# A change to a kernel

A Trainium2 kernel in Tile. Each change is traced through the code before it is run; then its result is given, and at the end why.

## The inputs

From the reference program:

~~~python
D_MODEL = 1024
BATCH = 1
SEQ = 1024
DEPTH = 1
GRID_W = 64
N_HEADS = 8
N_KV_HEADS = 2
HEAD_DIM = 64
ROPE_THETA = 10000.0
Q_BLOCK = 128
SSD_D_INNER = 1024
SSD_HEAD_DIM = 64
SSD_N_HEADS = SSD_D_INNER // SSD_HEAD_DIM
SSD_GROUPS = 2
SSD_HEADS_PER_GROUP = SSD_N_HEADS // SSD_GROUPS
SSD_D_STATE = 128
SSD_CONV_W = 5
SSD_CHUNK = 128
PEER_HEADS = 8
PEER_N_KEYS = 128
PEER_N_EXPERTS = PEER_N_KEYS * PEER_N_KEYS
PEER_D_QUERY = 256
PEER_D_HALF = PEER_D_QUERY // 2
PEER_TOPK = 16
PEER_TOKEN_BLOCK = 128
N_BRANCH = 2
EPS = 1e-6
ATT_Q_W = N_HEADS * HEAD_DIM
ATT_KV_W = N_KV_HEADS * HEAD_DIM
SSD_XBC_W = SSD_D_INNER + 2 * SSD_GROUPS * SSD_D_STATE
GATE_W = N_BRANCH * D_MODEL
IN_W = ATT_Q_W + 2 * ATT_KV_W + SSD_D_INNER + SSD_XBC_W + 2 * SSD_N_HEADS + GATE_W
kernel_name = 'hybrid_gqa_ssd_peer_encoder_block'
~~~

The reference program's inputs, by name, type and shape:

~~~text
x: float32 [1, 1024, 1024]
c: float32 [1, 1024]
ada_w: float32 [1, 1024, 6144]
ada_b: float32 [1, 6144]
norm1_w: float32 [1, 1024]
w_in: float32 [1, 1024, 5408]
q_gain: float32 [1, 64]
k_gain: float32 [1, 64]
conv_w: float32 [1, 5, 1536]
conv_b: float32 [1, 1536]
dt_bias_f: float32 [1, 16]
dt_bias_b: float32 [1, 16]
a_log_f: float32 [1, 16]
a_log_b: float32 [1, 16]
d_skip: float32 [1, 16]
ssd_norm_w: float32 [1, 1024]
w_attn_up: float32 [1, 512, 1024]
w_ssd_up: float32 [1, 1024, 1024]
w_out: float32 [1, 1024, 1024]
norm2_w: float32 [1, 1024]
peer_w_query: float32 [1, 1024, 2048]
peer_keys1: float32 [1, 8, 128, 128]
peer_keys2: float32 [1, 8, 128, 128]
peer_u: float32 [1, 16384, 1024]
peer_v: float32 [1, 16384, 1024]
final_norm_w: float32 [1024]
~~~

## The kernel

This version passes the check below. Parts that the changes do not touch are left out, as marked.

~~~python
from collections import deque
from contextlib import ExitStack
import numpy as np
import concourse.bass as bass
import concourse.tile as tile
from concourse import mybir
from concourse._compat import with_exitstack
F32 = mybir.dt.float32
FR = mybir.dt.float32r
BF = mybir.dt.bfloat16
I32 = mybir.dt.int32
U32 = mybir.dt.uint32
AF = mybir.ActivationFunctionType
OP = mybir.AluOpType
AX = mybir.AxisListType
PSUM = bass.MemoryType.PSUM
D = 1024
S = 1024
TB = 384
NT = S // 128
NB = -(-TB // 128)
TA = S - TB
TQ = NB * 128
NJ = -(-TA // 512)
W2 = TA // NJ
CUTS = [(0, TQ)] + [(TQ + j * W2, W2) for j in range(NJ)]
EPS = 1e-6
NEG = -3.0e38
EG = 3
NPARK = 72
BSTEP = 3
FSTEP = 2
NROW = 9
VG = 4
ROUTE = 2.3
QPOOL = 2
RSTEPS = 18
LEAD = 0.0
GTB = 1
PB = 7
NGA = 4
GB = 6
RDVE = 1
HOLD = 8
NAT = 8
DGET = 1.6
DLOAD = 1.6
WR = 3
NW = 1
KEEP = 4
SB = 3
NSTG = 2
WH = 2
WL = 2
VB = 3
M0 = 2
TBLK = max(w for w in range(4, 65, 4) if TA % w == 0)
C_ADAB, C_N1, C_N2, C_FN, C_SN, C_CW, C_CB, C_DS, C_QG, C_KG = 0, 48, 56, 64, 72, 80, 140, 152, 160, 161
N_COLS = 162
K_ID, K_SEL, K_ONE, K_FOLD, N_KA = 0, 128, 640, 768, 832
K_BSEL, K_QSEL, N_KN, K_HSEL, K_U, K_L, K_GT, K_LT, N_KB = 0, 32, 544, 544, 1568, 1696, 1824, 1952, 2080
K_IO, K_I50, N_KR = 0, 128, 178
PARKED = [c for c in range(128) if (c + 1) * NPARK // 128 > c * NPARK // 128]
PAIRS = [(a, b) for a in range(16) for b in range(16) if (a + 1) * (b + 1) <= 16]
LENS = [16 // (a + 1) for a in range(16)]
STARTS = [sum(LENS[:a]) for a in range(16)]
NCAND = len(PAIRS)
# ... lines 68 to 87 left out
    kr = np.zeros((128, N_KR), np.float32)
# ... lines 89 to 91 left out
def rope_tables():
    inv = (np.float32(10000.0) ** (-np.arange(0, 32, 2, dtype=np.float32) / np.float32(32))).astype(np.float32)
    t = np.arange(S)
    row, col = (t // 64).astype(np.float32), (t % 64).astype(np.float32)
    tab = np.zeros((2, 128, S), np.float32)
    for p in range(128):
        d = p % 64
        ang = (row if d < 32 else col) * inv[d % 16]
        tab[0, p] = np.cos(ang)
        tab[1, p] = np.sin(ang) * (-1.0 if d % 32 < 16 else 1.0)
    return tab
@with_exitstack
def block(ctx, tc, A, out, dbg=None):
    nc = tc.nc
    dbg = dbg or {}
    V, ACT, PE, POOL = nc.vector, nc.scalar, nc.tensor, nc.gpsimd
    RSPLIT = [None, (V, POOL), (V, V)][RDVE]
    def dump(name, i, ap):
        if name in dbg:
            nc.sync.dma_start(dbg[name][i], ap)
    def pool(name, side="left", space=None):
        kw = {"space": space} if space is not None else {"side": side}
        return tc.alloc_tile_pool(name=name, bufs=1, reuse_waits="tile", **kw)
    dram = ctx.enter_context(tc.tile_pool(name="dram", bufs=1, space=bass.MemoryType.DRAM))
    const = ctx.enter_context(tc.tile_pool(name="const", bufs=1))
    ka = const.tile([128, N_KA], F32, name="ka")
    nc.sync.dma_start(ka, A["ka"])
    cols = const.tile([128, N_COLS], F32, name="cols")
    nc.sync.dma_start(cols, A["cols"])
    rows = const.tile([128, 64], F32, name="rows")
    nc.sync.dma_start(rows, A["rows"].to_broadcast([128, 64]))
    mod = const.tile([128, 48], F32, name="mod")
    A1 = const.tile([128, 8], F32, name="A1")
    A2 = const.tile([128, 8], F32, name="A2")
    ident = ka[:, K_ID:K_ID + 128]
    one = ka[:, K_ONE:K_ONE + 128]
    def scratch(shape, name):
        return dram.tile(shape, F32, name=name)
# ... lines 130 to 139 left out
    def manual(*engines):
        m = tc.manual_schedule(engines={getattr(mybir.EngineType, e) for e in engines})
        m.__enter__()
        return lambda: m.__exit__(None, None, None)
    def f32(t):
        return t.bitcast(F32)
    def v2(ap):
        return ap.rearrange("p (s w) -> p s w", s=2)
    def split(src, hi, lo, eng=None):
        ACT.copy(hi, src)
        (eng or POOL).tensor_tensor(lo, src, f32(hi), op=OP.subtract)
    wp = pool("wp")
    def weights(src, kd, eng=None):
        hi = wp.tile([128, 8, 128], FR, name="wh", bufs=WH)
        lo = wp.tile([128, 8, 128], FR, name="wl", bufs=WL)
        for k in range(0, kd, 4):
            raw = wp.tile([128, 4, 128], F32, name="wr", bufs=WR)
            nc.sync.dma_start(raw, src[:, k:k + 4])
            split(raw, hi[:, k:k + 4], lo[:, k:k + 4], eng and eng[k // 4])
        return hi, lo
    def mm3(o, w, x, first, last):
        (wh, wl), (xh, xl) = w, x
        PE.matmul(o, lhsT=wh, rhs=xh, start=first, stop=False)
        PE.matmul(o, lhsT=wh, rhs=xl, start=False, stop=False)
        PE.matmul(o, lhsT=wl, rhs=xh, start=False, stop=last)
    def sums(sq, acc, n, first, last, sel=None):
        q = n // 4
        for i in range(4):
            PE.matmul(acc[32 * i:32 * i + 32, :q], lhsT=one[:, 0:32] if sel is None else sel,
                      rhs=sq[:, i * q:(i + 1) * q], start=first, stop=last)
    def rstd(p, acc, n, scale, bufs=1):
        q = n // 4
        t, r, w = (p.tile([128, q], F32, name=f"rstd{i}_{q}", bufs=bufs) for i in range(3))
        V.tensor_scalar(t, acc[:, :q], scale, EPS, op0=OP.mult, op1=OP.add)
        ACT.activation(r, t, AF.Sqrt)
        V.reciprocal(r, r)
        for _ in range(2):
            V.tensor_tensor(w, r, r, op=OP.mult)
            V.scalar_tensor_tensor(w, w, -0.5, t, op0=OP.mult, op1=OP.mult)
            V.scalar_tensor_tensor(r, w, 1.5, r, op0=OP.add, op1=OP.mult)
        return r
    def rbcast(o, rs, n, sel=None):
        q = n // 4
        w = n if n <= 512 else n // 2
        for i in range(4):
            s, at = divmod(i * q, w)
            dst = o[:, s, at:at + q] if n > 512 else o[:, at:at + q]
            PE.matmul(dst, lhsT=(ka[:, K_SEL + 128 * i:K_SEL + 128 * (i + 1)] if sel is None else sel[:, 128 * i:128 * (i + 1)]),
                      rhs=rs, start=True, stop=True, skip_group_check=True)
        return o if n > 512 else o[:, :n]
    psA = pool("psA", space=PSUM)
    def P2():
        return psA.tile([128, 2, 512], F32, name="pa", bufs=3)
    def P1():
        return psA.tile([128, 512], F32, name="pb", bufs=2)
    hp = pool("hp", "right")
    hh = hp.tile([128, 8, S], FR, name="hh")
    hl = hp.tile([128, 8, S], FR, name="hl")
    p0 = pool("p0")
    def ada(i0, i1, new, cs):
        for i in range(i0, i1):
            at = new()
            nc.sync.dma_start(at, A["adaT"][i])
            V.scalar_tensor_tensor(at, at, 1.0, cs, op0=OP.mult, op1=OP.mult, accum_out=mod[:, i:i + 1])
        V.tensor_add(mod[:, i0:i1], mod[:, i0:i1], cols[:, C_ADAB + i0:C_ADAB + i1])
    def condition(cs):
        nc.sync.dma_start(cs, A["cv"].to_broadcast([128, D]))
        ACT.activation(cs, cs, AF.Silu)
        return cs
    def at_tile():
        return p0.tile([128, D], F32, name="at", bufs=NAT)
    done = manual("DVE", "Pool", "Activation")
    cs = condition(p0.tile([128, D], F32, name="cs"))
    def shift_scale(m):
        ada(m, m + 1, at_tile, cs)
        ada(8 + m, 9 + m, at_tile, cs)
        V.scalar_tensor_tensor(A1[:, m:m + 1], mod[:, 8 + m:9 + m], 1.0, cols[:, C_N1 + m:C_N1 + m + 1], op0=OP.add, op1=OP.mult)
    for m in range(2):
        shift_scale(m)
    xt = p0.tile([128, 8, S], F32, name="xt")
    for m in range(8):
        nc.sync.dma_start(xt[:, m], A["xT"][:, m])
    FIRST = (4, 0, 1)
    acc = P1()
    for m in range(8):
        sq = p0.tile([128, S], F32, name="sq", bufs=2)
        ACT.activation(sq, xt[:, m], AF.Square)
        sums(sq, acc, S, m == 0, m == 7)
    raws = [p0.tile([128, 8, 128], F32, name="w3r", bufs=2) for _ in range(2)]
# ... lines 229 to 232 left out
    for raw in raws:
        W3.append([p0.tile([128, 8, 128], FR, name=n, bufs=2) for n in ("w3h", "w3l")])
        split(raw, *W3[-1])
    rb = p0.tile([128, S], F32, name="rb")
# ... lines 237 to 244 left out
        for (wh, wl), o in zip(W3, O3):
# ... lines 246 to 252 left out
    def w_in(m, dest):
        wh, wl = weights(A["wi"][m], 8)
        for j in range(2):
            o = dest(j)
            for kd in range(8):
                js = slice(j * 512, (j + 1) * 512)
                mm3(o, (wh[:, kd], wl[:, kd]), (hh[:, kd, js], hl[:, kd, js]), kd == 0, kd == 7)
            yield j, o
    pq = pool("pq", "right")
    qs = [pq.tile([128, S], FR, name=f"qs{h}") for h in range(8)]
    kh = [pq.tile([128, S], FR, name=f"kh{h}") for h in range(2)]
    kl = [pq.tile([128, S], FR, name=f"kl{h}") for h in range(2)]
    vs = pq.tile([128, 8, 2, 2, 64], FR, name="vs")
    pr = pool("pr")
    kb = pr.tile([128, N_KN], F32, name="kb")
    nc.sync.dma_start(kb, A["kb"][:, :N_KN])
    cos = pr.tile([128, S], F32, name="cos")
    sin = pr.tile([128, S], F32, name="sin")
    nc.sync.dma_start(cos, A["rope"][0])
    nc.sync.dma_start(sin, A["rope"][1])
    def raw_tile(m):
        raw = pr.tile([128, S], F32, name="raw", bufs=5)
        o = P2()
        for j, oj in w_in(m, lambda j: o[:, j]):
            ACT.copy(raw[:, j * 512:(j + 1) * 512], oj)
        return raw
    def norms(m, raw):
        sq = pr.tile([128, S], F32, name="sq")
        ACT.activation(sq, raw, AF.Square)
        acc = P1()
        sums(sq, acc, S, True, True, kb[:, K_BSEL:K_BSEL + 32])
        return m, raw, rstd(pr, acc, S, 1.0 / 64, 3)
    def values_of(raw):
        o = P2()
        for b in range(8):
            PE.transpose(o[:, b // 4, (b % 4) * 128:(b % 4 + 1) * 128], raw[:, b * 128:(b + 1) * 128], ident)
        ov = o.rearrange("p s (b k d) -> p (s b) k d", b=4, k=2)
        ACT.copy(vs[:, :, :, 0, :], ov)
        V.tensor_tensor(vs[:, :, :, 1, :], ov, f32(vs)[:, :, :, 0, :], op=OP.subtract)
    def heads(m, raw, r):
        rb = rbcast(P2(), r, S, kb[:, K_QSEL:K_QSEL + 512])
        g = cols[:, C_KG:C_KG + 1] if m == 4 else cols[:, C_QG:C_QG + 1]
        V.scalar_tensor_tensor(v2(raw), v2(raw), g, rb, op0=OP.mult, op1=OP.mult)
        sw = pr.tile([128, S], F32, name="sw")
        V.stream_shuffle(sw, raw, list(range(16, 32)) + list(range(16)))
        POOL.tensor_tensor(raw, raw, cos, op=OP.mult)
        V.tensor_tensor(sw, sw, sin, op=OP.mult)
        V.tensor_tensor(raw, raw, sw, op=OP.add)
# ... lines 301 to 316 left out
    for m, o in zip(FIRST, O3):
        raw = pr.tile([128, S], F32, name="raw", bufs=5)
# ... lines 319 to 337 left out
    dr = drp.tile([32, S], F32, name="dr")
    pc = pool("pc")
    half = pc.tile([128, 12], F32, name="half")
    V.tensor_scalar(half, cols[:, C_CB:C_CB + 12], 0.5, None, op0=OP.mult)
    def conv_tiles():
        for m in (8, 9, 10, 11, 12, 0, 1, 2, 3, 4, 5, 6, 7):
            if m == 12:
                for j, o in w_in(18, lambda j: psB.tile([128, 512], F32, name="w", bufs=1)):
# ... lines 346 to 348 left out
            pad = pc.tile([128, S + 4], F32, name="pad")
            POOL.memset(pad[:, 0:2], 0.0)
            POOL.memset(pad[:, S + 2:S + 4], 0.0)
            for j, o in w_in(6 + m, lambda j: psB.tile([128, 512], F32, name="w", bufs=1)):
                ACT.copy(pad[:, 2 + j * 512:2 + (j + 1) * 512], o)
            cv = pc.tile([128, S], F32, name="cv", bufs=2)
# ... lines 355 to 360 left out
            th = pc.tile([128, S], F32, name="th")
# ... lines 362 to 366 left out
    def probabilities(g, qb):
        for r in range(4):
            h = 4 * g + r
            o = psB.tile([128, 2, 512], F32, name="s", bufs=2)
# ... lines 371 to 374 left out
            st = pt.tile([128, 4], F32, name="st", bufs=6)
            V.tensor_reduce(st[:, 0:1], o, axis=AX.XY, op=OP.max)
            V.tensor_scalar(st[:, 1:2], st[:, 0:1], -0.125, None, op0=OP.mult)
            p = pt.tile([128, S], F32, name="p", bufs=PB)
# ... lines 379 to 382 left out
    def values(g, qb, P):
        oo = psB.tile([128, 512], F32, name="oo")
        def halves_of(sb):
            tp = psB.tile([128, 512], F32, name="tp", bufs=2)
            for r in range(4):
                PE.transpose(tp[:, r * 128:(r + 1) * 128], P[r][:, sb * 128:(sb + 1) * 128], ident)
            th = pt.tile([128, 512], FR, name="th", bufs=2)
            tl = pt.tile([128, 512], FR, name="tl", bufs=2)
            split(tp, th, tl, V)
            return th, tl
# ... lines 393 to 399 left out
        low = pt.tile([64, 512], F32, name="low")
        ACT.copy(low, oo[64:128, :])
        at = pt.tile([128, 2, 128], F32, name="at")
# ... lines 403 to 406 left out
    def gate_tiles():
        for m in range(24 - NGA, 24):
            t = pc.tile([128, S], F32, name="cv", bufs=2)
            for j, o in w_in(19 + m, lambda j: psB.tile([128, 512], F32, name="w", bufs=1)):
                ACT.copy(t[:, j * 512:(j + 1) * 512], o)
            nc.sync.dma_start(g_d[m - 8], t)
            yield
    def columns():
        yield from conv_tiles()
        yield from gate_tiles()
    conv = columns()
    vals = iter(())
    for g in range(2):
        for qb in range(8):
            P = []
# ... lines 422 to 429 left out
    for _ in vals:
        pass
    for _ in conv:
# ... lines 433 to 439 left out
    def C2():
        return psC.tile([128, 2, 512], F32, name="pa", bufs=2)
    def C1():
        return psC.tile([128, 512], F32, name="pb", bufs=4 - NW)
    kbp = pool("kbp")
    kb = kbp.tile([128, N_KB], F32, name="kb")
# ... lines 446 to 448 left out
    mr = kbp.tile([128, 2, 128], FR, name="mr")
    dtp = pool("dtp")
    av = dtp.tile([128, 8, 32], F32, name="av")
    avh = dtp.tile([128, 8, 32], FR, name="avh")
    avl = dtp.tile([128, 8, 32], FR, name="avl")
    dt = dtp.tile([128, 8, 32], F32, name="dt")
    dd = dtp.tile([128, 8, 32], F32, name="dd")
    tot = dtp.tile([128, 8, 32], F32, name="tot")
    ysum = dtp.tile([128, S // 4], F32, name="ysum")
# ... lines 458 to 460 left out
    def W1():
        return spare[0]() if spare else psC.tile([128, 512], F32, name="w", bufs=NW)
    part1 = []
    def fill():
        for m in range(24 - NGA):
            for j, o in w_in(19 + m, lambda j: W1()):
                t = ss.tile([128, 512], F32, name="zg", bufs=2)
# ... lines 468 to 477 left out
        am = p.tile([128, 8, S], FR, name="am")
        la1.append(p)
        la1.append(part1)
        for m in range(4):
            for j in range(2):
                js = slice(j * 512, (j + 1) * 512)
                t = p.tile([128, 512], F32, name="gt", bufs=3)
                nc.sync.dma_start(t, att_d[:, m, js])
                split(t, am[:, m, js], am[:, 4 + m, js], V)
        for m in range(8):
            wh, wl = weights(A["wau"][m], 4)
            part1.append(p.tile([128, S], F32, name="mh", bufs=8))
            for j in range(2):
                js = slice(j * 512, (j + 1) * 512)
                gt = p.tile([128, 512], F32, name="gt", bufs=3)
# ... lines 493 to 501 left out
    def step(k):
        nonlocal steps
        for _ in range(min(k, steps - KEEP)):
            steps -= 1
            next(filler, None)
    def discretize():
# ... lines 508 to 511 left out
        w5 = wd.tile([128, 5, 8, 32], F32, name="w5")
# ... lines 513 to 517 left out
        V.tensor_scalar(s_, e_, 2.0, None, op0=OP.add)
        V.reciprocal(s_, s_)
        V.tensor_tensor(s_, s_, e_, op=OP.mult)
        V.tensor_tensor(q_, s_, s_, op=OP.mult)
# ... lines 522 to 524 left out
        V.scalar_tensor_tensor(p_, p_, 1.0, s_, op0=OP.add, op1=OP.mult)
        V.tensor_scalar(vv, vv, 0.0, None, op0=OP.max)
        V.scalar_tensor_tensor(dt, p_, 2.0, vv, op0=OP.mult, op1=OP.add)
        ea = wd.tile([128, 32], F32, name="ea")
# ... lines 529 to 540 left out
        V.tensor_tensor(dd, dd, dt, op=OP.mult)
# ... lines 542 to 546 left out
    def tokens(c):
        cl = slice(c * 128, (c + 1) * 128)
        xc = ss.tile([128, 12, 128], F32, name="xc", bufs=2)
        nc.sync.dma_start(xc, xs_d[:, :, cl])
        o = C2()
        for m in range(8):
            PE.transpose(o[:, m // 4, (m % 4) * 128:(m % 4 + 1) * 128], xc[:, m], ident)
        xk = ss.tile([128, D], F32, name="xk")
        ACT.copy(v2(xk), o)
        return xc, xk
    def states(c, d, xc, xk):
# ... lines 558 to 560 left out
        bk = ss.tile([128, 256], F32, name="bk")
        ACT.copy(bk, o[:, :256])
        xd = ss.tile([128, D], F32, name="xd")
# ... lines 564 to 569 left out
    def advance(src, o, c, d):
        dst = ss.tile([128, D], F32, name="St", bufs=2)
        if src is None:
            ACT.copy(v2(dst), o)
            return dst
        t = ss.tile([128, D], F32, name="adv")
        V.tensor_tensor(t.rearrange("p (h d) -> p h d", h=16), src.rearrange("p (h d) -> p h d", h=16),
                        tot[:, c, 16 * d:16 * d + 16].unsqueeze(2).to_broadcast([128, 16, 64]), op=OP.mult)
        V.tensor_tensor(v2(dst), o, v2(t), op=OP.add)
        return dst
    def outputs(c, xc, xk, Sf):
# ... lines 581 to 585 left out
        cb = ss.tile([128, 2, 2, 128], F32, name="cb")
# ... lines 587 to 592 left out
        dec = ss.tile([16, 2, 128], F32, name="dec")
        ACT.activation(dec, o[0:16, :256].rearrange("p (d l) -> p d l", d=2), AF.Exp)
        Sb = None
        if c < 7:
            Sb = ss.tile([128, D], F32, name="Sb")
# ... lines 598 to 600 left out
        for g in range(2):
            R = []
            for d, msk in ((0, mU), (1, mL)):
                for nm, src in (("h", avh), ("l", avl)):
                    r = ss.tile([128, 8, 128], FR, name=f"r{d}{nm}")
# ... lines 606 to 613 left out
            E = ss.tile([128, 8, 128], F32, name="E")
            ACT.activation(E.rearrange("p (s h) l -> p s (h l)", s=2), o, AF.Exp)
            M = ss.tile([128, 8, 128], F32, name="M", bufs=2)
# ... lines 617 to 633 left out
            de = ss.tile([128, 2, 512], F32, name="de", bufs=2)
# ... lines 635 to 643 left out
            yt = ss.tile([128, 4, 128], F32, name="yt", bufs=2)
# ... lines 645 to 651 left out
            zt = ss.tile([128, 4, 128], F32, name="zt")
# ... lines 653 to 664 left out
    def cl_(c):
        return slice(c * 128, (c + 1) * 128)
# ... lines 667 to 683 left out
    def P2():
        return psD.tile([128, 2, 512], F32, name="pa", bufs=2)
    def P1():
        return psD.tile([128, 512], F32, name="pb", bufs=4)
    def flat(ap):
        return ap.rearrange("p s w -> p (s w)")
    spare.append(P1)
    r = rstd(dtp, ysum, S, 1.0 / D)
    for _ in range(KEEP // 2):
        next(filler, None)
    rb = flat(rbcast(P2(), r, S))
# ... lines 695 to 699 left out
    bx = bp.tile([128, NB, 128], F32, name="bx")
    bidx = bp.tile([128, NB, 128], I32, name="bidx")
    bg = bp.tile([128, NB, 128], F32, name="bg")
# ... lines 703 to 706 left out
    def firsts(nm, dt):
        return [la.tile([128, TQ], dt, name="b" + nm, bufs=8) for _ in range(8)]
    def others(nm, dt):
        return [hx.tile([128, TA], dt, name="a" + nm, bufs=8) for _ in range(8)]
    def halves(nm, dt):
        return list(zip(firsts(nm, dt), others(nm, dt)))
    def part(x, m, t0, n):
        return x[m][0][:, t0:t0 + n] if t0 + n <= TQ else x[m][1][:, t0 - TB:t0 - TB + n]
    def long(name, bufs=2):
        return (lt if name == "t" else lg).tile([128, S], F32, name=name, bufs=bufs)
    def spread(t, hi, lo, m):
        for t0, n in ((0, TQ), (TQ, S - TQ)):
            split(t[:, t0:t0 + n], part(hi, m, t0, n), part(lo, m, t0, n), None if t0 else V)
    def product(w, xh, xl, consume):
        wh, wl = w
        for t0, n in CUTS:
            o = P1()[:, :n]
            for kd in range(8):
                mm3(o, (wh[:, kd], wl[:, kd]), (part(xh, kd, t0, n), part(xl, kd, t0, n)), kd == 0, kd == 7)
            consume(t0, n, o)
# ... lines 727 to 738 left out
    for _ in filler:
# ... lines 740 to 743 left out
    def side(k):
        return lg.tile([128, (TQ, TA)[k]], F32, name=f"gt{k}", bufs=2)
    ml = la1.tile([128, 8, S], FR, name="am")
    mh = []
    for m in range(8):
# ... lines 749 to 752 left out
        mh.append(la1.tile([128, S], FR, name="mh", bufs=8))
        def gate(t0, n, o):
            c0 = TQ if t0 else 0
            gt = gts[t0 > 0]
            c = slice(c0, c0 + gt.shape[-1])
            V.tensor_tensor(gt[:, t0 - c0:t0 - c0 + n], o, gt[:, t0 - c0:t0 - c0 + n], op=OP.mult)
            if t0 + n == c.stop:
                V.tensor_tensor(gt, gt, part1[m][:, c], op=OP.add)
                split(gt, mh[m][:, c], ml[:, m, c])
                dump("merged", (m, slice(None), c), gt)
        product(weights(A["wsu"][m], 8), yh, yl, gate)
    x1 = halves("h", F32)
    squares = {}
    def total(lo, acc):
        if lo in squares:
            m, sq = squares.pop(lo)
            sums(sq, acc, sq.shape[-1], m == 0, m == 7)
    def mixed_out(cuts, acc):
        lo, hi = cuts[0][0], sum(cuts[-1])
        W, O = {}, {}
        def begin(m):
            W[m] = weights(A["wo"][m], 8)
            O[m] = [P1()[:, :n] for _, n in cuts]
        def onto(m, kds):
            wh, wl = W[m]
            for (t0, n), o in zip(cuts, O[m]):
                for kd in kds:
                    mm3(o, (wh[:, kd], wl[:, kd]), (mh[kd][:, t0:t0 + n], ml[:, kd, t0:t0 + n]), kd == 0, kd == 7)
# ... lines 781 to 800 left out
    def normed(cuts, acc):
# ... lines 802 to 806 left out
        rb = rbcast(P1() if n <= 512 else P2(), r, n)
        rbs = [rb] if n <= 512 else [rb[:, j, :n // 2] for j in range(2)]
        yield
        for m in range(8):
# ... lines 811 to 816 left out
            if lo == 0:
# ... lines 818 to 820 left out
                hc = lg.tile([128, NB, 128], F32, name="hc", bufs=2)
                ACT.copy(hc, o[:, :NB * 128].rearrange("p (b c) -> p b c", b=NB))
                nc.sync.dma_start(h2t_d[:, :, m * 128:m * 128 + 128].rearrange("b p c -> p b c"), hc)
            dump("h2", (m, slice(None), slice(lo, hi)), h)
            yield
    ends = CUTS[:1], CUTS[1:]
    accs = P1(), P1()
    for _ in mixed_out(ends[0], accs[0]):
        pass
    xh, xl = ([[b, None] for b in firsts(nm, FR)] for nm in "hl")
    norm = normed(ends[0], accs[0])
    for m, _ in enumerate(mixed_out(ends[1], accs[1])):
        next(norm, None)
        if m > 1:
            next(norm, None)
    for _ in norm:
# ... lines 837 to 840 left out
    kr = rt.tile([128, N_KR], F32, name="kr")
    nc.sync.dma_start(kr, A["kr"])
    iota = kr[:, K_IO:K_IO + 128]
    for nm, x in zip("hl", (xh, xl)):
# ... lines 845 to 849 left out
    best = [bw.tile([128, 4, 2, 8, 16], F32, name="best", bufs=2) for _ in range(2)]
    where = [bw.tile([128, 4, 2, 8, 16], U32, name="where", bufs=2) for _ in range(2)]
    sp = pool("sp", "right")
    keys = sp.tile([128, 16, 128], F32, name="keys")
    nc.sync.dma_start(keys, A["keys"])
    def query(w, q, cuts):
        wh, wl = w
        for t0, n in cuts:
            o = P1()[:, :n]
            for kd in range(8):
                mm3(o, (wh[:, kd], wl[:, kd]), (part(xh, kd, t0, n), part(xl, kd, t0, n)), kd == 0, kd == 7)
            ACT.copy(q[:, t0:t0 + n], o)
            yield n * 24 * 4.2e-4
    def score(m, q, blks):
        n = len(blks)
        s = sp.tile([128, n, 128], F32, name="s", bufs=SB)
        for i0 in range(0, n, 4):
            o = P1().rearrange("p (b k) -> p b k", b=4)
            some = blks[i0:i0 + 4]
            for i, b in enumerate(some):
                PE.matmul(o[:, i], lhsT=q[:, b * 128:(b + 1) * 128], rhs=keys[:, m], start=True, stop=True, skip_group_check=True)
            ACT.copy(s[:, i0:i0 + len(some)], o[:, :len(some)])
        return s
    def top(m, s, b):
        h, x = divmod(m, 2)
        t = sp.tile([128, 128], F32, name="st", bufs=2)
        v, w = best[b // 4][:, b % 4, x, h], where[b // 4][:, b % 4, x, h]
        V.max(v[:, 0:8], s)
        V.match_replace(t, v[:, 0:8], s, NEG)
        V.max(v[:, 8:16], t)
        V.max_index(w[:, 0:8], v[:, 0:8], s)
        V.max_index(w[:, 8:16], v[:, 8:16], t)
    def new_q():
        return sp.tile([128, S], F32, name="q", bufs=2)
    norm = normed(ends[1], accs[1])
    next(norm)
    for m in range(16):
        q = new_q()
        for _ in query(weights(A["wq"][m], 8), q, CUTS[:1]):
# ... lines 889 to 892 left out
        for b in range(NB):
            top(m, s[:, b], b)
    psD.release()
    psE = pool("psE", space=PSUM)
    def P1():
        return psE.tile([128, 512], F32, name="pb", bufs=6)
    def wide():
        return psE.tile([128, 2, 512], F32, name="gx")
    routed = {}
    ready = []
    def route(blk):
        def T(shape, name, dt=F32, bufs=1):
            return rd.tile(shape, dt, name=name, bufs=bufs)
# ... lines 906 to 908 left out
        V.tensor_scalar(fi[:, 0], fi[:, 0], 128.0, None, op0=OP.mult)
        cand = T([128, 8, NCAND], "rc")
        cidx = T([128, 8, NCAND], "rx")
        for a in list(range(5)) + [5, 8]:
            na = {5: 3, 8: 8}.get(a, 1)
            nb = LENS[a]
            s0 = STARTS[a]
            for src, dst in ((v, cand), (fi, cidx)):
                if nb > 1:
                    V.tensor_tensor(dst[:, :, s0:s0 + na * nb].rearrange("p h (a b) -> p h a b", a=na),
# ... lines 919 to 926 left out
        for h in range(8):
            tmp = T([128, NCAND], "ru", bufs=2)
            a, b, c = sc[:, h, 0:8], sc[:, h, 8:16], cand[:, h]
            V.max(a, c)
# ... lines 931 to 939 left out
        g = T([128, 8, 16], "rg")
        V.tensor_tensor(g, sc, sc[:, :, 0:1].to_broadcast([128, 8, 16]), op=OP.subtract)
        ACT.activation(g, g, AF.Exp)
        oh = {}
        def picked(h):
            V.tensor_reduce(ex[:, h], oh.pop(h), axis=AX.X, op=OP.add)
        for h in range(8):
            oh[h] = T([128, 16, NCAND], "ro", bufs=2)
            V.tensor_tensor(oh[h], kr[:, K_I50:K_I50 + NCAND].unsqueeze(1).to_broadcast([128, 16, NCAND]),
                            pf[:, h].unsqueeze(2).to_broadcast([128, 16, NCAND]), op=OP.is_equal)
            POOL.tensor_tensor(oh[h], oh[h], cidx[:, h:h + 1].to_broadcast([128, 16, NCAND]), op=OP.mult)
            yield
            if h:
# ... lines 953 to 955 left out
        sm = T([128, 8, 2], "rm")
        V.tensor_reduce(sm[:, :, 0:1], g, axis=AX.X, op=OP.add)
        V.reciprocal(sm[:, :, 1:2], sm[:, :, 0:1])
        V.tensor_tensor(g, g, sm[:, :, 1:2].to_broadcast([128, 8, 16]), op=OP.mult)
        gf = g.rearrange("p h k -> p (h k)")
        dump("ex", blk, exf)
        dump("gw", blk, gf)
        if blk < NB:
            V.tensor_copy(bidx[:, blk], exf)
            V.tensor_copy(bx[:, blk], exf)
            V.tensor_copy(bg[:, blk], gf)
            ready.append(blk)
            yield
            return
# ... lines 970 to 978 left out
    def across(ef):
        o = P1()
        for i in range(3):
            PE.transpose(o[:, i * 128:(i + 1) * 128], ef[:, i], ident)
        ig = ip.tile([128, 3, 128], F32, name="rig", bufs=NT - TB // 128)
        ACT.copy(ig.rearrange("p a b -> p (a b)"), o[:, :384])
        return ig
    def final(p, src, t0, n, x1):
        tl = slice(t0, t0 + n)
        nc.sync.dma_start(x1, x1_d[:, :, tl])
        acc = P1()
        for m in range(8):
            V.scalar_tensor_tensor(x1[:, m], src[m // 4][:, m % 4], mod[:, 40 + m:41 + m], x1[:, m], op0=OP.mult, op1=OP.add)
            sq = p.tile([128, n], F32, name="fsq", bufs=2)
            ACT.activation(sq, x1[:, m], AF.Square)
            sums(sq, acc, n, m == 0, m == 7)
        yield "v"
        r = rstd(p, acc, n, 1.0 / D)
        yield "v"
        rb = rbcast(P1(), r, n)
        for m in range(8):
            V.scalar_tensor_tensor(x1[:, m], x1[:, m], cols[:, C_FN + m:C_FN + m + 1], rb, op0=OP.mult, op1=OP.mult)
        nc.sync.dma_start(out[:, :, tl], x1)
    def fetched():
        zb = [rt.tile([128, 4, 160], F32, name=f"zb{i}") for i in range(2)]
# ... lines 1004 to 1006 left out
        def rows(tab, idx):
            r = rt.tile([128, D], F32, name="br", bufs=NROW)
            POOL.indirect_dma_start(out=r, out_offset=None, in_=A[tab],
                                    in_offset=bass.IndirectOffsetOnAxis(ap=idx, axis=0))
            return r
        def drain(keep):
            while sum(n for n, _ in ahead) > keep:
                yield from ahead.pop(0)[1]()
        for b in range(NB):
            assert b in ready
            a = rt.tile([128, 128], F32, name="ba", bufs=2)
            ixt = rt.tile([128, 128], I32, name="ixt", bufs=2)
            aT = rt.tile([128, 128], F32, name="aT")
            st = rt.tile([128, D], F32, name="br", bufs=NROW)
            nc.sync.dma_start(st, h2t_d[b])
            hrow = []
            def begin(st=st, hrow=hrow):
                hrow.append(wide())
                ACT.copy(hrow[0], v2(st))
                return
                yield
            def dot(s, r, a=a, hrow=hrow):
                V.scalar_tensor_tensor(v2(r), v2(r), 1.0, hrow[0], op0=OP.mult, op1=OP.mult, accum_out=a[:, s:s + 1])
                return
                yield
            def flipped(b=b, ixt=ixt):
                o = P1()
                PE.transpose(o[:, :128], bx[:, b], ident)
                V.tensor_copy(ixt, o[:, :128])
            def weights_of(b=b, a=a, aT=aT):
                ACT.activation(a, a, AF.Gelu_apprx_tanh)
                V.tensor_tensor(a, a, bg[:, b], op=OP.mult)
                yield "u"
                o = P1()
                PE.transpose(o[:, :128], a, ident)
                ACT.copy(aT, o[:, :128])
            ahead.append((0, begin))
            for s in range(128):
                r = rows("u", bidx[:, b, s:s + 1])
                ahead.append((1, lambda s=s, r=r, dot=dot: dot(s, r)))
                yield from drain(NROW - 1)
                if s == 96:
                    flipped()
                yield "u"
            ahead.append((0, weights_of))
            acc = []
            def add(i, R, aT=aT, acc=acc):
                if not acc:
                    acc.append(wide())
                z = zb[i // VG % 2]
                if i % VG == 0:
                    ACT.copy(z[:, :, 31:31 + 32 * VG:32], aT.rearrange("p (g i) -> p g i", g=4)[:, :, i:i + VG])
                at = 31 + 32 * (i % VG) - i
                for h in range(2):
# ... lines 1061 to 1065 left out
            def finish(b=b, acc=acc):
                s = rt.tile([128, D], F32, name="bacc")
                ACT.copy(v2(s), acc[0])
                yield "v"
                o = [P1().rearrange("p (m t) -> p m t", m=4) for _ in range(2)]
                for m in range(8):
                    PE.transpose(o[m // 4][:, m % 4], s[:, m * 128:(m + 1) * 128], ident)
                x1 = rt.tile([128, 8, 128], F32, name="bacc")
                yield "v"
                yield from final(rt, o, b * 128, 128, x1)
            for i in range(32):
                R = []
                for g in range(4):
                    R.append(rows("v", ixt[:, 32 * g + i:32 * g + i + 1]))
                    yield from drain(NROW - 2 - g)
                    yield "v"
                ahead.append((4, lambda i=i, R=R, add=add: add(i, R)))
            ahead.append((0, finish))
        yield from drain(0)
        while ahead:
            yield from ahead.pop(0)[1]()
    fetch = fetched()
    credit = 0.0
    gone = 0
    def step_fetch():
        nonlocal gone
        gone += 1
        return next(fetch, None)
    def pump(k):
        nonlocal credit
        credit += k
        while credit >= 1:
            credit -= 1
            step_fetch()
# ... lines 1100 to 1108 left out
    def load():
        src = next(sources, None)
        if src is not None:
            loaded.append(weights(src, 8, halves_by))
    load()
    load()
    def hidden_parts(c):
# ... lines 1116 to 1123 left out
        a = dn.tile([128, TA], F32, name="a", bufs=2)
# ... lines 1125 to 1128 left out
    def parking():
        for i, c in enumerate(PARKED):
            for a in hidden_parts(c):
                if a is not None:
                    nc.sync.dma_start(a_d[i], a)
                yield
    park = parking()
    def quad(ig, t):
        x = gp.tile([128, 2, 4, 128], F32, name="quad", bufs=GB)
        V.tensor_tensor(x, iota.unsqueeze(1).unsqueeze(1).to_broadcast([128, 2, 4, 128]),
                        ig[:, 0:2, t:t + 4].unsqueeze(3).to_broadcast([128, 2, 4, 128]), op=OP.is_equal)
        if t // 4 % 4 < QPOOL:
            POOL.tensor_tensor(x[:, 1], x[:, 1], ig[:, 2, t:t + 4].unsqueeze(2).to_broadcast([128, 4, 128]), op=OP.mult)
        else:
            for j in range(4):
                ACT.activation(x[:, 1, j], x[:, 1, j], AF.Identity, scale=ig[:, 2, t + j:t + j + 1])
        return x
    def place(stg, q, x):
        o = P1()
        ov = o.rearrange("p (i t) -> p i t", t=4)
        for j in range(4):
            PE.matmul(ov[:, :, j], lhsT=x[:, 1, j], rhs=x[:, 0, j], start=True, stop=True, skip_group_check=True)
        w = 128 // NSTG
        for k in range(NSTG):
            ACT.copy(stg[k][:, :, q * 4:q * 4 + 4], ov[:, w * k:w * k + w])
    part_us = 6 * TA * 4.5e-4
    park_dma = (DLOAD + TA * 2.5e-3 / 1.6 * DLOAD / 1.6) / 4
    at_pe = at_dve = at_dma = 0.0
    parks = early = 0
    def feed():
        nonlocal at_pe, at_dve, at_dma
        if not early:
            at_dma = max(at_pe, at_dve)
        while at_dma < max(at_pe, at_dve):
            kind = step_fetch()
            if kind is None:
                at_dma = 1e9
                break
            at_dma += DGET
            if kind == "u":
                at_dve += 1.25
            else:
                at_pe += 0.46
    def run(job, us):
        nonlocal at_dve
        next(job, None)
        at_dve += us
        feed()
    def parked_part():
        nonlocal parks, at_pe, at_dma
        parks += 1
        at_pe += part_us
        at_dma += park_dma
        next(park, None)
    def hide(us, lead=0.0):
        nonlocal at_pe
        at_pe += us
        while at_pe < at_dve + lead and parks < 4 * NPARK - HOLD:
            parked_part()
        feed()
    def route_first():
        nonlocal early
        for blk in range(NB):
            for _ in route(blk):
                yield
            early = 1
    rest = range(NB, NT)
    tops = deque()
    rout = route_first()
    done = manual("PE", "DVE", "Pool")
    def follow(us):
        nonlocal at_pe
        at_pe += us
        feed()
        while at_dve < at_pe:
            if tops:
                top(*tops.popleft())
                run(iter(()), 1.4)
            if at_dve < at_pe:
                if next(rout, 0) == 0:
                    run(iter(()), at_pe - at_dve)
                else:
                    run(iter(()), ROUTE)
    q0 = None
    for m in range(17):
        if m < 16:
            q = new_q()
            for us in query(loaded.popleft(), q, CUTS[1:]):
                follow(us)
            load()
            at_dma += DLOAD
        if q0 is not None:
            s = score(m - 1, q0, rest)
            follow(0.22 * len(rest))
            tops.extend((m - 1, s[:, i], b) for i, b in enumerate(rest))
        q0 = q
        if m < 16:
            for _ in range(4):
                parked_part()
                follow(0.0)
    while tops:
        top(*tops.popleft())
        run(iter(()), 1.4)
        hide(0.0)
    for _ in rout:
        run(iter(()), ROUTE)
        hide(0.0)
    sp.release()
    b0 = TB // 128
    crossed = {}
    halves_by = RSPLIT
    for blk in rest:
        steps = 0
        for _ in route(blk):
# ... lines 1243 to 1249 left out
    for blk in sorted(routed):
        crossed[blk] = across(routed.pop(blk))
    rd.release()
    bw.release()
    gp = pool("gp", "right")
    stg = None
    def placed():
        nonlocal stg
        t, x = made.pop(0)
        if t % TBLK == 0:
            stg = [gp.tile([128, 128 // NSTG, TBLK], F32, name="stg", bufs=NSTG + 1) for _ in range(NSTG)]
        place(stg, t % TBLK // 4, x)
        if (t + 4) % TBLK == 0:
            w = 128 // NSTG
            for u in range(NSTG):
                nc.sync.dma_start(G_d[:, t // TBLK, w * u:w * u + w], stg[u])
    made = []
    for t in range(TB, S, 4):
        blk = t // 128
        made.append((t - TB, quad(crossed[blk], t % 128)))
        run(iter(()), 1.4)
        at_dma += 0.8
        if len(made) == GB:
            placed()
            hide(0.9)
        else:
            hide(0.0)
    while made:
        placed()
    done()
    gp.release()
    ip.release()
    d2 = pool("d2")
    acc = d2.tile([128, 8, TA], F32, name="acc")
    groups = [range(i, min(i + EG, 128)) for i in range(0, 128, EG)]
    MIX = 3 * EG * TA * 4.5e-4
# ... lines 1286 to 1288 left out
    W = {}
    def turns(grp):
        full = [k for k in range(len(grp)) if grp[k] not in PARKED]
        return full[:1] + [k for k in range(len(grp)) if grp[k] in PARKED] + full[1:]
    jobs = []
    def tick(us, dma=0.0):
        nonlocal at_pe, at_dma
        if jobs:
            jobs.pop(0)()
        at_pe += us
        at_dma += dma
        feed()
    def hidden(c):
        for a in hidden_parts(c):
            tick(part_us, DLOAD / 4)
        return a
    def parked(c):
        a = dn.tile([128, TA], F32, name="a", bufs=2)
        nc.sync.dma_start(a, a_d[PARKED.index(c)])
        return a
    def weigh(c, a, gt):
        av_ = a.rearrange("p (b t) -> p b t", t=TBLK)
        V.tensor_tensor(av_, av_, gt, op=OP.mult)
        wh = d2.tile([128, TA], FR, name="Wh", bufs=EG + 1)
        wl = d2.tile([128, TA], FR, name="Wl", bufs=EG + 1)
        split(a, wh, wl, V)
        W[c] = (wh, wl)
    T = {}
    def vtab(c, u):
        raw = d2.tile([128, 4, 128], F32, name="vr", bufs=VB)
        nc.sync.dma_start(raw, A["v"][128 * c:128 * (c + 1), 512 * u:512 * u + 512].rearrange("p (a b) -> p a b", a=4))
        hi = d2.tile([128, 4, 128], FR, name=f"vh{u}", bufs=EG)
        lo = d2.tile([128, 4, 128], FR, name=f"vl{u}", bufs=EG)
        split(raw, hi, lo, V)
        T[c, u] = (hi, lo)
        nonlocal at_dma
        at_dma += DLOAD / 2
    def mixed(grp, halves=(range(NJ),), during={}, after=None):
        seq = [grp[i] for i in turns(grp)]
        for hv, m in [(hv, m) for hv in halves for m in range(8)]:
            for j in hv:
                js = slice(j * W2, (j + 1) * W2)
                o = P1()[:, :W2]
                for n, c in enumerate(seq):
                    wh, wl = W[c]
                    vh, vl = T[c, m // 4]
                    mm3(o, (vh[:, m % 4], vl[:, m % 4]), (wh[:, js], wl[:, js]), n == 0, n == len(grp) - 1)
                if after is not None:
                    after(m, j, js, o)
                elif grp is groups[0]:
                    ACT.copy(acc[:, m, js], o)
                else:
                    V.tensor_tensor(acc[:, m, js], acc[:, m, js], o, op=OP.add)
            if m in during:
                during[m]()
            tick(MIX)
    done = manual("DVE", "Pool")
    def places(grp):
        gt = d2.tile([128, TA // TBLK, EG, TBLK], F32, name="gt", bufs=GTB)
        nc.sync.dma_start(gt[:, :, :len(grp)], G_d[:, :, grp[0]:grp[-1] + 1])
        return gt
    gt = places(groups[0])
    parks = 4 * NPARK - parks
    at_dma += load_dma * EG
    for i, _ in enumerate(park):
        tick(part_us, park_dma)
        if parks - 1 - i in groups[0]:
            vtab(parks - 1 - i, 0)
    for gi, grp in enumerate(groups):
        if gi:
            gt = places(grp)
            at_dma += load_dma * (len(grp) + sum(c in PARKED for c in grp))
        todo = turns(grp)
        c0 = grp[todo[0]]
        a0 = parked(c0) if c0 in PARKED else hidden(c0)
        def w0():
            weigh(c0, a0, gt[:, :, todo[0]])
        if gi == 0:
            w0()
        else:
            during = {M0: w0}
            for k, c in enumerate(grp):
                during[4 + k] = lambda c=c: vtab(c, 0)
            mixed(groups[gi - 1], during=during)
        jobs.extend(lambda c=c: vtab(c, 1) for c in grp)
        for k in todo[1:]:
            c = grp[k]
            if c in PARKED:
                weigh(c, parked(c), gt[:, :, k])
                tick(0)
            else:
                weigh(c, hidden(c), gt[:, :, k])
    while jobs:
        tick(0)
    pump(10 ** 4)
    done()
    for m in range(8):
        x1 = rt.tile([128, TA], F32, name="br", bufs=NROW)
        nc.sync.dma_start(x1, x1_d[:, m, TB:])
        V.scalar_tensor_tensor(acc[:, m], acc[:, m], mod[:, 40 + m:41 + m], x1, op0=OP.mult, op1=OP.add)
    total = [P1(), None]
    def last(m, j, js, o):
        x = acc[:, m, js]
        V.scalar_tensor_tensor(x, o, mod[:, 40 + m:41 + m], x, op0=OP.mult, op1=OP.add)
        sq = rt.tile([128, W2], F32, name="br", bufs=NROW)
        ACT.activation(sq, x, AF.Square)
        if m == 0 and j:
            total[1] = P1()
        sums(sq, total[j], W2, m == 0, m == 7)
        if m == 7:
            rb = rbcast(P1(), rstd(rt, total[j], W2, 1.0 / D), W2)
# ... lines 1400 to 1413 left out
_INS = ["xT", "cv", "adaT", "wi", "wau", "wsu", "wo", "wq", "keys", "u", "uT", "v", "cols", "rows", "ka", "kb", "kr", "rope"]
def lay_out(x, c, ada_w, ada_b, norm1_w, w_in, q_gain, k_gain, conv_w, conv_b, dt_bias_f, dt_bias_b, a_log_f, a_log_b,
            d_skip, ssd_norm_w, w_attn_up, w_ssd_up, w_out, norm2_w, peer_w_query, peer_keys1, peer_keys2, peer_u, peer_v,
            final_norm_w):
    def tiles(w):
        k, n = w.shape
        return w.reshape(k // 128, 128, n // 128, 128).transpose(2, 1, 0, 3).reshape(n // 128, 128, k)
    def col(a):
        return a.reshape(-1, 128).T
# ... lines 1423 to 1425 left out
    cols = np.concatenate([
        col(ada_b[0]), col(norm1_w[0]), col(norm2_w[0]), col(final_norm_w), col(ssd_norm_w[0]),
        conv_w[0].T.reshape(12, 128, 5).transpose(1, 0, 2).reshape(128, 60), col(conv_b[0]),
        col(np.repeat(d_skip[0], 64)), col(np.tile(q_gain[0], 2)), col(np.tile(k_gain[0], 2))], axis=1)
# ... lines 1430 to 1438 left out
_SHAPES = {"wi": (43, 128, 8, 128), "wsu": (8, 128, 8, 128), "wo": (8, 128, 8, 128), "wq": (16, 128, 8, 128)}
def build(nc, arrays, out, dbg=None):
    A = {}
    for n in _INS:
        a = arrays[n]
        A[n] = nc.dram_tensor(n, a.shape, mybir.dt.from_np(a.dtype), kind="ExternalInput").ap()
    with tile.TileContext(nc) as tc:
        block(tc, A, out, dbg)
def prepare(inputs):
    arr = lay_out(**{n: np.asarray(a) for n, a in inputs.items()})
    return {n: np.ascontiguousarray(a.reshape(_SHAPES.get(n, a.shape))) for n, a in arr.items()}
def kernel(**inputs):
    import concourse.bacc as bacc
    from concourse.bass_utils import run_bass_kernel_spmd
    arrays = prepare(inputs)
    nc = bacc.Bacc("TRN2", target_bir_lowering=False, num_devices=1)
    out = nc.dram_tensor("out", (128, 8, S), F32, kind="ExternalOutput").ap()
    build(nc, arrays, out)
    r = run_bass_kernel_spmd(nc, [arrays], core_ids=[0])
    o = r.results[0]["out"]
    return np.ascontiguousarray(o.transpose(2, 1, 0).reshape(1, S, D))
~~~

## The check

Each version is built for the chip and then run in the instruction-level simulator with its race detector on. The run must end, and the outputs must be finite and agree with the reference within bounds. A version can fail by a data race, a semaphore race, a deadlock, NaN or inf, wrong values, a read of memory that it has not written, or a refusal by the build. The simulator fills memory that was never written with NaN and refuses most reads of bytes that still belong to an earlier tile. Tile gives a tile its slot at its first write; tiles of one tag take their slots in the order in which the code first writes them, while other ready work may be reordered; a deadlock over slots is found when the kernel is built. The race detector takes semaphore waits and drains, with what follows from them, as order. Queue order serves between TensorE's matmuls and transposes, except in the row-tile case below; on another engine it does not order a compute instruction's write after an earlier compute instruction's read, whatever the distance. It also counts as data races, when nothing orders them, two engines on one PSUM bank and 32-partition quadrant, reads included; two matmuls from different row tiles of one tiling mode into one bank and quadrant; and two Pool instructions in which different Q7 cores both read or both write the same 16 partitions, the cores being counted from each operand's start partition. A wait on an engine's compute instruction covers its earlier compute instructions. Most reads of SBUF or PSUM bytes last written under another tensor's name are refused, padding included.

## Change 1, to the kernel above

~~~diff
--- before.py
+++ after.py
@@ -32,7 +32,7 @@
 FSTEP = 2
 NROW = 9
 VG = 4
-ROUTE = 2.3
+ROUTE = 1.9
 QPOOL = 2
 RSTEPS = 18
 LEAD = 0.0
@@ -840,7 +840,6 @@
     rt = pool("rt", "right")
     kr = rt.tile([128, N_KR], F32, name="kr")
     nc.sync.dma_start(kr, A["kr"])
-    iota = kr[:, K_IO:K_IO + 128]
     for nm, x in zip("hl", (xh, xl)):
         for p, a in zip(x, others(nm, FR)):
             p[1] = a
@@ -894,8 +893,13 @@
             top(m, s[:, b], b)
     psD.release()
     psE = pool("psE", space=PSUM)
+    io = psE.tile([128, 512], F32, name="io")
+    ACT.copy(io[:, :N_KR], kr)
+    iota, i50 = io[:, K_IO:K_IO + 128], io[:, K_I50:K_I50 + NCAND]
+    banks = [0, 0]
     def P1():
-        return psE.tile([128, 512], F32, name="pb", bufs=6)
+        banks[0] += banks[1]
+        return psE.tile([128, 512], F32, name="io" if banks[0] % 6 == 5 else "pb", bufs=1 if banks[0] % 6 == 5 else 5)
     def wide():
         return psE.tile([128, 2, 512], F32, name="gx")
     routed = {}
@@ -945,7 +949,7 @@
             V.tensor_reduce(ex[:, h], oh.pop(h), axis=AX.X, op=OP.add)
         for h in range(8):
             oh[h] = T([128, 16, NCAND], "ro", bufs=2)
-            V.tensor_tensor(oh[h], kr[:, K_I50:K_I50 + NCAND].unsqueeze(1).to_broadcast([128, 16, NCAND]),
+            V.tensor_tensor(oh[h], i50.unsqueeze(1).to_broadcast([128, 16, NCAND]),
                             pf[:, h].unsqueeze(2).to_broadcast([128, 16, NCAND]), op=OP.is_equal)
             POOL.tensor_tensor(oh[h], oh[h], cidx[:, h:h + 1].to_broadcast([128, 16, NCAND]), op=OP.mult)
             yield
@@ -986,16 +990,28 @@
     def final(p, src, t0, n, x1):
         tl = slice(t0, t0 + n)
         nc.sync.dma_start(x1, x1_d[:, :, tl])
-        acc = P1()
+        yield "w"
+        yield "w"
+        yield "w"
         for m in range(8):
-            V.scalar_tensor_tensor(x1[:, m], src[m // 4][:, m % 4], mod[:, 40 + m:41 + m], x1[:, m], op0=OP.mult, op1=OP.add)
-            sq = p.tile([128, n], F32, name="fsq", bufs=2)
-            ACT.activation(sq, x1[:, m], AF.Square)
-            sums(sq, acc, n, m == 0, m == 7)
-        yield "v"
+            V.scalar_tensor_tensor(x1[:, m], src[:, m // 4, m % 4], mod[:, 40 + m:41 + m], x1[:, m], op0=OP.mult, op1=OP.add)
+        yield "w"
+        o = wide()
+        acc = o[:, 0]
+        for m in range(0, 8, 2):
+            some = []
+            for _ in range(2):
+                some.append(p.tile([128, n], F32, name="fsq", bufs=2))
+                ACT.activation(some[-1], x1[:, m + len(some) - 1], AF.Square)
+            yield "w"
+            for i, sq in enumerate(some):
+                sums(sq, acc, n, m + i == 0, m + i == 7)
+        yield "w"
         r = rstd(p, acc, n, 1.0 / D)
-        yield "v"
-        rb = rbcast(P1(), r, n)
+        yield "w"
+        yield "w"
+        yield "w"
+        rb = rbcast(o[:, 1], r, n)
         for m in range(8):
             V.scalar_tensor_tensor(x1[:, m], x1[:, m], cols[:, C_FN + m:C_FN + m + 1], rb, op0=OP.mult, op1=OP.mult)
         nc.sync.dma_start(out[:, :, tl], x1)
@@ -1035,8 +1051,11 @@
                 V.tensor_copy(ixt, o[:, :128])
             def weights_of(b=b, a=a, aT=aT):
                 ACT.activation(a, a, AF.Gelu_apprx_tanh)
+                yield "w"
                 V.tensor_tensor(a, a, bg[:, b], op=OP.mult)
-                yield "u"
+                yield "w"
+                yield "w"
+                yield "w"
                 o = P1()
                 PE.transpose(o[:, :128], a, ident)
                 ACT.copy(aT, o[:, :128])
@@ -1065,13 +1084,14 @@
                 yield
             def finish(b=b, acc=acc):
                 s = rt.tile([128, D], F32, name="bacc")
+                yield "w"
                 ACT.copy(v2(s), acc[0])
-                yield "v"
-                o = [P1().rearrange("p (m t) -> p m t", m=4) for _ in range(2)]
+                yield "w"
+                yield "w"
+                o = wide().rearrange("p s (m t) -> p s m t", m=4)
                 for m in range(8):
-                    PE.transpose(o[m // 4][:, m % 4], s[:, m * 128:(m + 1) * 128], ident)
+                    PE.transpose(o[:, m // 4, m % 4], s[:, m * 128:(m + 1) * 128], ident)
                 x1 = rt.tile([128, 8, 128], F32, name="bacc")
-                yield "v"
                 yield from final(rt, o, b * 128, 128, x1)
             for i in range(32):
                 R = []
@@ -1163,6 +1183,8 @@
             kind = step_fetch()
             if kind is None:
                 at_dma = 1e9
+                break
+            if kind == "w":
                 break
             at_dma += DGET
             if kind == "u":
@@ -1267,7 +1289,7 @@
     for t in range(TB, S, 4):
         blk = t // 128
         made.append((t - TB, quad(crossed[blk], t % 128)))
-        run(iter(()), 1.4)
+        run(iter(()), 1.3)
         at_dma += 0.8
         if len(made) == GB:
             placed()
@@ -1277,6 +1299,7 @@
     while made:
         placed()
     done()
+    banks[1] = 1
     gp.release()
     ip.release()
     d2 = pool("d2")
@@ -1311,7 +1334,10 @@
         V.tensor_tensor(av_, av_, gt, op=OP.mult)
         wh = d2.tile([128, TA], FR, name="Wh", bufs=EG + 1)
         wl = d2.tile([128, TA], FR, name="Wl", bufs=EG + 1)
-        split(a, wh, wl, V)
+        ACT.copy(wh, a)
+        if jobs:
+            jobs.pop(0)()
+        V.tensor_tensor(wl, a, f32(wh), op=OP.subtract)
         W[c] = (wh, wl)
     T = {}
     def vtab(c, u):
@@ -1365,17 +1391,21 @@
             weigh(c0, a0, gt[:, :, todo[0]])
         if gi == 0:
             w0()
+            jobs.extend(lambda c=c: vtab(c, 1) for c in grp)
         else:
-            during = {M0: w0}
-            for k, c in enumerate(grp):
-                during[4 + k] = lambda c=c: vtab(c, 0)
+            def first(grp=grp):
+                jobs.append(lambda: vtab(grp[0], 0))
+                w0()
+            during = {M0: first}
+            for k, c in enumerate(grp[1:]):
+                during[5 + k] = lambda c=c: vtab(c, 0)
             mixed(groups[gi - 1], during=during)
-        jobs.extend(lambda c=c: vtab(c, 1) for c in grp)
+            jobs.extend(lambda c=c: vtab(c, 1) for c in grp)
         for k in todo[1:]:
             c = grp[k]
             if c in PARKED:
                 weigh(c, parked(c), gt[:, :, k])
-                tick(0)
+                feed()
             else:
                 weigh(c, hidden(c), gt[:, :, k])
     while jobs:
~~~

### Trace

1. The hunks, in order.
 - `ROUTE` goes from 2.3 to 1.9, a build-time estimate.
 - The early `iota` from `kr` goes away.
 - In psE a new tile `io` (one bank) receives `kr`. `iota` and `i50` become PSUM views, and `P1` picks tag "pb" (bufs 5) or "io" (bufs 1) by a counter.
 - `route` reads `i50`.
 - `final` takes one `wide()` (tag "gx") for sums and broadcast, two "fsq" tiles per pair, and more "w" yields.
 - `weights_of` and `finish` get "w" yields; `finish` transposes into `wide()`.
 - `feed` stops at "w".
 - The quad cost is 1.3; `banks[1] = 1` comes after placement.
 - `weigh` runs a job between its ACT copy and its subtract.
 - The group loop moves `vtab(grp[0], 0)` to m = 2, keeps the others at m = 5 and 6, and uses `feed()` for parked parts.

2. PSUM space. io 1 + pb 5 + gx 2 = 8 banks, the same 8 as 6 + 2. The `io` shape [128, 512] F32 and bufs 1 agree between its first use and `P1`. That sum is exact.

3. Contents of `io`. `ACT.copy(io[:, :N_KR], kr)` writes 178 columns. `iota` is 0:128, and `i50` is 128:178 since NCAND = 16+8+5+4+3+2+2+2+8 = 50. Every read lies in written columns. The two printed readers are `V.tensor_tensor` with `pf` or `ig` in SBUF as the second input, so one PSUM input each, as the PSUM page of the Trainium skill requires. The POOL operations read `oh`, `cidx`, `x` and `ig`, none of them in PSUM. ACT writes the bank once, and Tile's tracking makes DVE wait for it. Unprinted uses of `iota` in `route` are not judged.

4. Reuse of the io bank. While `banks[1]` is 0, `banks[0]` stays 0 and every P1 is "pb". All routes and all 160 quads are issued before `banks[1] = 1`, so the next "io" tile waits only for earlier readers. With five pb slots before that, each `place` bank is freed by its ACT copies, and a parked part keeps only an accumulator or two. Five suffice on what is printed.

5. `final` and `finish` on "gx". The order is `acc[0]` → copy to `s` → transposes into `o` → eight V reads → the second `wide()` → sums in bank 0, rbcast in bank 1 → V reads. Each tile's last reader is issued before the next tile's first write, and `drain` runs `finish` to its end before the next `begin`. `src[:, m // 4, m % 4]` has shape [128, 128] from [128, 2, 4, 128]. `sums` with n = 128 writes [32, 32] in each of four quadrants; start is set only at m = 0 (m + i == 0). The four rbcast starts clear bits in the other bank only, so the finished sums stand. The two fsq tiles are written, then read by PE, before the next pair. Both tags close.

6. `feed`. None sets 1e9 and breaks; "w" breaks without a charge; the next call resumes. `pump(10 ** 4)` exceeds the number of yields (about 270 per block, 3 blocks). Could a lower ROUTE trip `assert b in ready`? A block has 256 row steps, and a smaller ROUTE charges DVE less, so `feed` advances the fetch less per route step; "w" steps cost it turns as well. The tendency is towards routing being ahead, though unprinted yields prevent an exact count.

7. Job order and the T keys. A group leaves three `vtab(c, 1)` jobs. With two parked members the two weighs pop two; a hidden member pops more by ticks. One at most is left, and a tick of the next group's first `hidden` takes it, before the next `mixed`. Key `T[c, 1]` is first read at m = 4, so it exists. At m = 2 `jobs` is empty, `first` appends `vtab(grp[0], 0)`, and the pop in `weigh` takes that one. m = 5 and 6 supply `grp[1]` and `grp[2]`. At gi = 0 the job list is empty in `w0`, which the `if jobs` covers.

8. Does `vtab(grp[0], 0)` at m = 2 deadlock? "vh0" has EG = 3 slots, all held by the old group until its m = 3 matmuls, issued later. So `ACT.copy(hi)` waits for PE at m = 3, and DVE, in manual order, waits at the `lo` subtract. The m = 3 matmuls need old Wh/Wl (four slots, three old), old T, and two P1 banks. Earlier P1 banks are freed by the V adds of m ≤ 2, which stand before the blocked subtract. The PE is not manual here. For an "io" turn at m = 3, the tile six calls back is from m = 0 or 1, already drained. That much makes progress.

9. Could a fetch P1 come between and reverse that? Tiles of one tag are first written in code order, so a `weights_of` transpose issued in the tick of m = 2 stands before m = 3's tile. It waits on `V.tensor_tensor(a, a, bg[:, b])`. If that multiply came after `w0` in DVE order, a cycle would exist. Three "w" yields lie between multiply and `P1()`, each ending one `feed`, and only one tick lies between `w0` and m = 3. The multiply is therefore before `w0`. `flipped` reads `bx`, long complete, and takes one bank. `finish` and `final` no longer call P1. The cycle does not form.

10. Long-lived accumulators with the "io" tag. `total = [P1(), None]` stays live through eight m of the last group. If `total[0]` had `banks[0] % 6 == 5`, the sixth P1 later would wait for it for ever. The count after enabling: 42 mixed × 16 = 672; 56 unparked experts × 2 = 112, taking two accumulators per expert (`hidden_parts` is partly left out); HOLD = 8 parts left, two experts, 4 calls, if `hide` reached its limit. That is 788, which is 2 mod 6.

11. The fetch's odd calls: two per block, `flipped` and `weights_of`. Rough time at enabling: DVE 112 (tops) + about 274 (routes, taking 18 steps each) + 208 (quads) + 1.25 × 128 = 754 us. DMA time for rows is about 754 − 72 − 208 − 18 − 128 = 328 us, near 205 steps. That is in the v rows of block 0, between about 135 and about 352. PE wants about 745 us up to that limit, before the v rows, so parking may or may not reach its limit. Four calls remain, so if the limit is reached `total[0]` is number 788 + 4 + 1 = 793, 1 mod 6: "pb". `total[1]` is 11 calls later if halves are separate (0 mod 6), or 3 later if together (4): "pb" either way. The other "pb" tiles rotate in the remaining slots. The estimate of the rows has a wide margin, but the count rests on that limit and on partly unprinted counts.

12. `weigh` itself. `ACT.copy(wh, a)` and the subtract read the same `a`; the job between touches only vr, vh and vl. The `vh1` job after `mixed` waits for m = 7's matmuls, which are issued earlier. Nothing new is unordered there.

13. Weighing. No race, unwritten read or illegal operand appears. The riskiest new access is the early `vtab(grp[0], 0)` in slots still read at m = 3, closed by `jobs.append(lambda: vtab(grp[0], 0))` blocking only on PE work whose banks are freed earlier, and by the three "w" yields before `o = P1()`. The remaining doubt is the slot of `total`, a possible deadlock. The forecast is that the version should pass.

Verdict before the run: it passes the check (chance of passing: 72 in 100).

### Result

The version deadlocked.

~~~text
DeadlockException: Deadlock detected!
Tile s_13794 (needed by I-13800, InstTensorCopy from kernel.py::870) is waiting for a slot of tag 's' (without tag= or offset=, a tile's tag is its name) of pool 'sp' (bufs=3); all of that tag's slots are held by s_13198, s_13387, s_13584.
Tile wh_14058 (needed by I-14062, InstTensorCopy from kernel.py::149) is waiting for a slot of tag 'wh' (without tag= or offset=, a tile's tag is its name) of pool 'wp' (bufs=2); all of that tag's slots are held by wh_13867, wh_13968.
Tile pb_13989 (needed by I-13993, InstMatmult from kernel.py::162) is waiting for a slot of tag 'pb' (without tag= or offset=, a tile's tag is its name) of pool 'psE' (bufs=5); all of that tag's slots are held by pb_13795, pb_13801, pb_13979, pb_13985, pb_13988.
Tile wr_14163 (needed by I-14164, InstDMACopy from kernel.py::157) is waiting for a slot of tag 'wr' (without tag= or offset=, a tile's tag is its name) of pool 'wp' (bufs=3); all of that tag's slots are held by wr_14060, wr_14064, wr_14159.
If the tiles on a line above must be live at the same time, raise bufs= for their tag or give some of them another tag.
  line 1486, in kernel: build(nc, arrays, out)
  line 1475, in build: with tile.TileContext(nc) as tc:
~~~

## Trying a fix

The `s` line names `ACT.copy` in `score`: the copies to `s_13794` are stuck because three older `s` tiles await `top` calls. With five blocks a score takes two banks, so `pb_13795`, `pb_13801` and, one score later, `pb_13979`, `pb_13985` stay full. `pb_13988` and `pb_13989` are likely one hidden part's accumulator pair, the fifth and sixth banks. `bufs=5` in `P1` set it off; six sufficed. PE is manual and stops at I-13993, so `wh_14058` gets no slot; its split likely blocks DVE or Pool ahead of the queued tops. The trace's step 4 missed score banks waiting for `s`. All eight banks are used, so a repair must have the oldest tile's tops issued before a fourth `s` is written: at most `SB - 1` scores may remain in `tops`. That needs no memory.

~~~diff
--- before.py
+++ after.py
@@ -1241,4 +1241,7 @@
             at_dma += DLOAD
         if q0 is not None:
+            while len(tops) > (SB - 1) * len(rest):
+                top(*tops.popleft())
+                run(iter(()), 1.4)
             s = score(m - 1, q0, rest)
             follow(0.22 * len(rest))
~~~

At most ten tops stay queued before a score, so the new `s` waits only for reads issued earlier, and its two banks drain without later DVE work. The cycle closes nowhere else that is printed. Earlier tops shift the fetch and the routes slightly, which touches `assert b in ready` and the P1 count that decides the slot of `total`; a sixth-turn accumulator there would still deadlock. Left-out P1 users remain a doubt, yet passing is more likely. Chance of passing: 77 in 100.

The patched version passed the check.

The pass confirms that bounding `tops` before `score` closes the deadlock. It cures the fault and keeps the whole change, though some `top` calls move ahead of route and fetch steps; the patched version was not run on a chip. The accumulator pair and the blocking split were guesses at left-out lines. `bufs=5` was not tested apart from `ROUTE = 1.9`, so that it "set it off" is likely and not shown. That a repair "must" keep at most `SB - 1` scores in `tops` is also too strong: the bound is enough, but no run shows that it is needed. A larger `SB` is another place, untried, and costs SBUF.

## Why change 1 failed

The deciding rule is that a tile's slot comes free only after its last reader, so on a manually ordered engine that reader must not stand behind an instruction that waits, directly or through other engines, on the reuse. It is inferred from the stated check, the message and the manual order in the code. The old kernel had no bound on `tops` either; its sixth `pb` bank likely protected it, though no run separated that bank from the old `ROUTE`.

On a chip. The build stops while the instructions are being ordered, so no program exists and nothing reaches a chip.

The trace in hindsight. No step visited `score` or the three slots of `s`; step 11 counted `tops` only as DVE time. Step 4 closed with "Five suffice on what is printed" after weighing only `place` and parked parts. Step 6 tested `ROUTE` only against `assert b in ready`. Step 13 therefore named the wrong remaining doubt.

The printed code gave the warning. One trip of `m` adds five tops and about 14.5 us to `at_pe` (two cuts of 3.23, 1.1 for the score, four parts of 1.73). If `follow` pairs each 1.4 top with a 1.9 route step, that lets out roughly 4.4 tops per trip; at the old 2.3 the same pairing gives about 3.9, so this count does not show that the old pacing kept the queue shorter. Once `early` is set, `feed` adds 1.25 to `at_dve` per "u" row, which leaves less room for tops. Nothing limited the queue to ten tops before a score, the number at which the new `s` waits only for reads already issued.

The doubt in steps 10 and 11 about `total` concerns lines that the patched version keeps, and it passed.

To carry over. When a change alters a build-time cost or takes a PSUM slot in a manually ordered section, check for each queue of deferred readers that no slot's last reader stands, in its engine's order, behind work that waits on the reuse of that slot, and count the banks that a blocked copy keeps. Issuing the reader before the write that reuses the slot is a simple way to ensure this, if nothing ahead of the reader waits on that reuse.
